# A change to a kernel

A Trainium2 kernel in raw Bass for eight cores. Each change is traced through the code before it is run; then its result is given, and at the end why.

## The inputs

From the reference program:

~~~python
D_MODEL = 1024
BATCH = 8
SEQ = 2048
DEPTH = 1
GLA_HEADS = 4
GLA_DK = 64
GLA_DV = 128
GLA_GATE_RANK = 16
GLA_GATE_NORMALIZER = 16.0
GLA_CHUNK = 64
MLA_HEADS = 8
MLA_NOPE = 64
MLA_ROPE = 32
MLA_QK = MLA_NOPE + MLA_ROPE
MLA_V = 64
MLA_Q_RANK = 256
MLA_KV_RANK = 128
ROPE_BASE = 10000.0
Q_BLOCK = 128
GLA_WIDTH = GLA_HEADS * GLA_DV
MLA_WIDTH = MLA_HEADS * MLA_V
MIX_WIDTH = GLA_WIDTH + MLA_WIDTH
IN_SPLITS = (GLA_HEADS * GLA_DK, GLA_HEADS * GLA_DK, GLA_WIDTH, GLA_WIDTH,
             GLA_GATE_RANK, GLA_GATE_RANK, MLA_Q_RANK, MLA_KV_RANK, MLA_ROPE)
IN_WIDTH = sum(IN_SPLITS)
N_GROUPS = 4
EXPERTS_PER_GROUP = 8
TOP_K_IN_GROUP = 2
D_EXPERT = 256
EPS = 1e-6
kernel_name = 'hybrid_gla_mla_hmoe_encoder_block'
def setup_inputs(seed: int = 0) -> dict:
    key = jax.random.key(seed)
    ks = jax.random.split(key, 24)
    L = DEPTH
    f32 = jnp.float32
    def nrm(k, shape, fan_in):
        return jax.random.normal(k, shape, f32) * fan_in ** -0.5
    def gain(k, shape):
        return 1.0 + 0.05 * jax.random.normal(k, shape, f32)
    def bias(k, shape):
        return 0.01 * jax.random.normal(k, shape, f32)
    return {
        'x': jax.random.normal(ks[0], (BATCH, SEQ, D_MODEL), f32),
        'positions': jnp.broadcast_to(jnp.arange(SEQ, dtype=jnp.int32)[None, :], (BATCH, SEQ)),
        'norm1_gain': gain(ks[1], (L, D_MODEL)),
        'w_in': nrm(ks[2], (L, D_MODEL, IN_WIDTH), D_MODEL),
        'gla_gk_fwd_w': nrm(ks[3], (L, GLA_GATE_RANK, GLA_HEADS * GLA_DK), GLA_GATE_RANK),
        'gla_gk_fwd_b': bias(ks[4], (L, GLA_HEADS * GLA_DK)),
        'gla_gk_bwd_w': nrm(ks[5], (L, GLA_GATE_RANK, GLA_HEADS * GLA_DK), GLA_GATE_RANK),
        'gla_gk_bwd_b': bias(ks[6], (L, GLA_HEADS * GLA_DK)),
        'gla_out_gain': gain(ks[7], (L, GLA_DV)),
        'mla_q_gain': gain(ks[8], (L, MLA_Q_RANK)),
        'mla_w_qb': nrm(ks[9], (L, MLA_Q_RANK, MLA_HEADS * MLA_QK), MLA_Q_RANK),
        'mla_kv_gain': gain(ks[10], (L, MLA_KV_RANK)),
        'mla_w_kvb': nrm(ks[11], (L, MLA_KV_RANK, MLA_HEADS * (MLA_NOPE + MLA_V)), MLA_KV_RANK),
        'q_norm_gain': gain(ks[12], (L, MLA_QK)),
        'k_norm_gain': gain(ks[13], (L, MLA_QK)),
        'w_out': nrm(ks[14], (L, MIX_WIDTH, D_MODEL), MIX_WIDTH),
        'norm2_gain': gain(ks[15], (L, D_MODEL)),
        'w_router_group': nrm(ks[16], (L, D_MODEL, N_GROUPS), D_MODEL),
        'b_router_group': bias(ks[17], (L, N_GROUPS)),
        'w_router_expert': nrm(ks[18], (L, D_MODEL, N_GROUPS * EXPERTS_PER_GROUP), D_MODEL),
        'b_router_expert': bias(ks[19], (L, N_GROUPS * EXPERTS_PER_GROUP)),
        'w_expert_gate': nrm(ks[20], (L, N_GROUPS, EXPERTS_PER_GROUP, D_MODEL, D_EXPERT), D_MODEL),
        'w_expert_up': nrm(ks[21], (L, N_GROUPS, EXPERTS_PER_GROUP, D_MODEL, D_EXPERT), D_MODEL),
        'w_expert_down': nrm(ks[22], (L, N_GROUPS, EXPERTS_PER_GROUP, D_EXPERT, D_MODEL), D_EXPERT),
    }
~~~

## The kernel

This version passes the check below. Parts that the changes do not touch are left out, as marked.

~~~python
import contextlib
import math
import numpy as np
import ml_dtypes
import concourse.bass as bass
import concourse.mybir as mybir
from concourse.bass_utils import run_bass_kernel_spmd
F32 = mybir.dt.float32
BF16 = mybir.dt.bfloat16
I32 = mybir.dt.int32
ALU = mybir.AluOpType
AF = mybir.ActivationFunctionType
AX = mybir.AxisListType
S_LEN = 2048
D = 1024
NT = 16
EPS = 1e-6
PI = math.pi
HT = 96
CAP = 2 * HT
HROW = D
HW = HROW // 2
# ... lines 23 to 28 left out
class Op:
    __slots__ = ("eng", "fn", "deps", "signal", "sig", "dma", "dsem", "dval", "alld", "n", "seg", "idx", "nbytes", "tag", "raw")
class Sched:
    ENGS = ("pe", "act", "dve", "pool", "sp")
    def __init__(self, nc, n_dma_sems=None):
        self.nc = nc
        self.ops = {e: [] for e in self.ENGS}
        self.n_dma_sems = dict(n_dma_sems or {"pool": 64, "sp": 24, "act": 8, "dve": 8, "pe": 8})
# ... lines 37 to 41 left out
        self.seg = 0
        self.nops = 0
        self.noresched = set()
# ... lines 45 to 58 left out
    def alias(self, new_names, old_names):
        if self.stopped:
            return
        for nn in new_names:
            tn = self.t(nn)
            for on in old_names:
                to = self.t(on)
                if to.w is not None:
                    tn.r.append(to.w)
                tn.r.extend(to.r)
# ... lines 69 to 82 left out
    def op(self, eng, fn, reads=(), writes=(), dma=False, n=64, nbytes=0, raw=False, after=()):
# ... lines 84 to 88 left out
        o.nbytes = nbytes
        o.seg = self.seg
# ... lines 91 to 94 left out
        o.dma = dma
# ... lines 96 to 98 left out
        reads = self._tl(reads)
        writes = self._tl(writes)
# ... lines 101 to 120 left out
        reads = list(dict.fromkeys(reads))
# ... lines 122 to 143 left out
        if dma:
            self.dma_count[eng] += 1
            self.dma_since_barrier.append(o)
# ... lines 147 to 160 left out
    def reschedule(self):
# ... lines 162 to 171 left out
        for sg in sorted(segs):
# ... lines 173 to 203 left out
            while left:
                best = None
                for e in self.ENGS:
# ... lines 207 to 212 left out
                    for o in rl:
                        st = max(rtime[id(o)], ef)
# ... lines 215 to 221 left out
                st, o = best
                e = o.eng
                ready[e].remove(o)
                d = self._dur(o)
# ... lines 226 to 232 stand in the diff
                for u in users.get(id(o), ()):
# ... lines 234 to 238 left out
        self.ops = new
    def emit(self, es, final_wait_ops=()):
# ... lines 241 to 243 left out
        sems = {e: es.enter_context(nc.semaphore("s_" + e)) for e in self.ENGS}
        dsems = {e: [es.enter_context(nc.semaphore("d_%s_%d" % (e, i)))
# ... lines 246 to 261 left out
        for e in self.ENGS:
            ops = self.ops[e]
# ... lines 264 to 322 left out
def bcast_ap(ap, pattern):
    return bass.AP(ap.tensor, ap.offset, [list(ap.ap[0])] + [list(p) for p in pattern])
def build(debug=False, stop_after=None):
    nc = bass.Bass("TRN2", target_bir_lowering=False)
    dr = lambda n, s, dt=F32: nc.dram_tensor(n, list(s), dt, kind="ExternalInput")
    x_d = dr("x", [S_LEN, D])
    pos_d = dr("pos", [128, NT], I32)
    g1_d = dr("norm1_gain", [1, D])
    win_d = dr("w_in", [D, 1984])
    gkf_w = dr("gla_gk_fwd_w", [16, 256])
    gkf_b = dr("gla_gk_fwd_b", [1, 256])
    gkb_w = dr("gla_gk_bwd_w", [16, 256])
    gkb_b = dr("gla_gk_bwd_b", [1, 256])
    go_d = dr("gla_out_gain", [128, 1])
    gqa_d = dr("mla_q_gain", [1, 256])
    wqb_d = dr("mla_w_qb", [256, 768])
    gkva_d = dr("mla_kv_gain", [1, 128])
    wkvb_d = dr("mla_w_kvb", [128, 1024])
    gqn_d = dr("q_norm_gain", [1, 96])
    gkn_d = dr("k_norm_gain", [1, 96])
# ... lines 343 to 351 left out
    invf_d = dr("c_invf", [128, 32])
    tri_d = dr("c_tri", [128, 128], BF16)
    rtc_d = dr("c_route", [128, 128])
    lrb_d = dr("c_lrbias", [64, 1])
# ... lines 356 to 366 left out
    S = Sched(nc)
    A = Alloc(nc)
    op = S.op
    final_ops = []
    with contextlib.ExitStack() as es:
        PW = [es.enter_context(nc.psum_tensor("pb%d" % i, [128, 1024], F32)) for i in range(4)]
        PWb = [p.bitcast(BF16) for p in PW]
        P = [PW[i // 2][:, (i % 2) * 512:(i % 2) * 512 + 512] for i in range(8)]
        Pb = [PWb[i // 2][:, (i % 2) * 1024:(i % 2) * 1024 + 1024] for i in range(8)]
        PN = ["P%d" % i for i in range(8)]
# ... lines 377 to 381 left out
        def dma(q, out, in_, reads=(), writes=(), **kw):
            return op(q, lambda e: e.dma_start(out=out, in_=in_, **kw), reads=reads, writes=writes, dma=True,
                      nbytes=fsz(out) * 4 * 128)
        def act(out, in_, func, reads, writes, **kw):
            return op("act", lambda e: e.activation(out=out, in_=in_, func=func, **kw), reads=reads, writes=writes,
                      n=fsz(out))
# ... lines 388 to 390 left out
        def tt(eng, out, in0, in1, o, reads, writes):
            return op(eng, lambda e: e.tensor_tensor(out=out, in0=in0, in1=in1, op=o), reads=reads, writes=writes,
                      n=fsz(out))
        def ts(eng, out, in0, s1, s2, o0, o1, reads, writes):
            if o1 is None:
                return op(eng, lambda e: e.tensor_scalar(out=out, in0=in0, scalar1=s1, scalar2=None, op0=o0),
                          reads=reads, writes=writes, n=fsz(out))
            return op(eng, lambda e: e.tensor_scalar(out=out, in0=in0, scalar1=s1, scalar2=s2, op0=o0, op1=o1),
                      reads=reads, writes=writes, n=fsz(out))
        def stt(out, in0, sc, in1, o0, o1, reads, writes):
            return op("dve", lambda e: e.scalar_tensor_tensor(out=out, in0=in0, scalar=sc, in1=in1, op0=o0, op1=o1),
                      reads=reads, writes=writes, n=fsz(out))
        def mm(out, lhsT, rhs, start, stop, reads, writes):
            return op("pe", lambda e: e.matmul(out, lhsT=lhsT, rhs=rhs, start=start, stop=stop),
                      reads=reads, writes=writes, n=fsz(rhs) * (4 if rhs.dtype == F32 else 1))
        def tr(out, in_, ident, reads, writes):
            return op("pe", lambda e: e.transpose(out=out, in_=in_, identity=ident), reads=reads, writes=writes, n=128)
        def cp(eng, out, in_, reads, writes):
            if eng == "act":
                return act(out, in_, AF.Copy, reads, writes)
            return op(eng, lambda e: e.tensor_copy(out=out, in_=in_), reads=reads, writes=writes, n=fsz(out))
        def memset(eng, ap, val, writes):
            return op(eng, lambda e: e.memset(ap, val), writes=writes, n=fsz(ap))
        def bcast_row(dram, n):
            return bass.AP(dram, 0, [[0, 128], [1, n]])
# ... lines 416 to 436 left out
        mixM = A("mixM", [128, 4, S_LEN], BF16, at=M0)
        qhT = A("qhT", [128, 8, S_LEN], BF16, at=QH0)
        khT = A("khT", [128, 8, S_LEN], BF16, at=KH0)
        vA = A("vA", [128, 4, NT, 192], BF16, at=VA0)
        rp = region(WKP, SB_END)
        gout = rp("gout", [128, 1], F32)
# ... lines 443 to 446 left out
        hT = R("hT", [128, 8, 1024], BF16)
# ... lines 448 to 450 left out
        wg = R("w_in_gla", [128, 8, 1568], BF16)
        wlr = R("wlr", [128, 8, 64], BF16)
        cs = R("cs", [128, NT, 64], F32)
        gqa = R("gqa", [128, 384], F32)
        gqk = R("gqkr", [128, 2, 32], F32)
        gcol = R("gcol", [128, 2], F32)
        st1 = R("st1", [128, 8], F32)
        invf = R("invf", [128, 32], F32)
        posi = R("posi", [128, NT], I32)
        posf = R("posf", [128, NT], F32)
        lrb = R("lrb", [64, 1], F32)
# ... lines 462 to 465 left out
        ab = [R("ab%d" % i, [128, 384], BF16) for i in range(2)]
        abT = [R("abT%d" % i, [128, 3, 128], BF16) for i in range(2)]
        sqn = R("sqn", [128, 16, 96], BF16)
        rg = [R("rg%d" % i, [128, 16, 32], F32) for i in range(2)]
        rg2 = R("rg2", [128, 16, 48], F32)
        rb = R("rb", [128, 16, 32], F32)
        qkf = [R("qkf%d" % i, [128, 16, 96], BF16) for i in range(2)]
        MR = region(M0, QH0)
# ... lines 474 to 476 left out
        lrst = MR("lrst", [64, 512], F32)
        pad0 = MR("pad0", [HT, HW], F32)
        waug = MR("waug", [64, 512], F32)
# ... lines 480 to 490 left out
        def stage_piece(after=()):
            if npc[0] >= 32 * NPC:
                return
            e_ = ORDER[npc[0] // NPC]
            c_ = npc[0] % NPC
            npc[0] += 1
            op("pool", lambda e: e.dma_start(out=wbf[e_ * 128:(e_ + 1) * 128, c_ * PCW:(c_ + 1) * PCW],
                                             in_=bass.AP(wexp_d, e_ * 128 * 6144 + c_ * PCW, [[6144, 128], [1, PCW]])),
               writes=["wbf%d_%d" % (e_, c_)], dma=True, nbytes=PCW * 4 * 128, after=after)
            S.dma_since_barrier.pop()
        S.noresched.add(S.seg)
        dma("sp", xt[0][:, :], x_d[0:128, :], writes=["xt0"])
# ... lines 503 to 531 stand in the diff
        dma("pool", wrbf[:, 4:36], wre_d[:, :], writes=["wrbf"])
        dma("pool", wobf[:, :], wout_d[:, :], writes=["wobf"])
        S.dma_since_barrier = S.dma_since_barrier[:-3]
# ... lines 535 to 566 left out
        def st_A1(t):
# ... lines 568 to 570 left out
            sI = "A%d" % i
# ... lines 572 to 582 left out
        def st_E1a(t):
            i = t % 2
            sI = "_%d" % i
# ... lines 586 to 588 left out
            act(sqjb[:, 256:384], P[0][:, 256:384], AF.Square, ["P0"], ["stqA" + sI],
                accum_out=stq[i][:, 1:2], scale=SQ2)
# ... lines 591 to 599 stand in the diff
            p1v = Pb[0][:, 0:384].rearrange("p (c n) -> p c n", c=3)
# ... lines 601 to 605 left out
        def st_E2(t):
            i = t % 2
            sI = "_%d" % i
# ... lines 609 to 634 left out
        def st_Lr(t):
            i = t % 2
# ... lines 637 to 645 stand in the diff
            tt("pool", rb[:, :, :], rg2[:, :, 16:48], c2, ALU.mult, ["rg2", "cs"], ["rb"])
            tt("pool", qkf[i][:, :, 64:96], rg[i][:, :, :], rb[:, :, :], ALU.add, ["rg" + sI, "rb"], ["qkf" + sI])
        def st_Lt(t, half):
            i = t % 2
            sI = "_%d" % i
            tsl = slice(t * 128, (t + 1) * 128)
            p6v = Pb[1][:, :].rearrange("p (h n) -> p h n", h=8)
# ... lines 653 to 662 stand in the diff
            hn = "hT_%d" % (g % 2)
            bk = 6 + nst["b"] % 2
            nst["b"] += 1
            if kind == "v":
                t = 4 * g + idx
                for kc in range(8):
                    mm(P[bk][:, :], hT[:, kc, hslot(t)], wg[:, kc, 512:1024], kc == 0, kc == 7, [hn, "wg"], [PN[bk]])
# ... lines 670 to 675 stand in the diff
                    lhsT = wg[:, kc, idx * 128:(idx + 1) * 128]
                elif kind == "k":
                    lhsT = wg[:, kc, 256 + idx * 128:256 + (idx + 1) * 128]
                elif kind == "g":
                    lhsT = wg[:, kc, 1024 + idx * 128:1024 + (idx + 1) * 128]
# ... lines 681 to 687 stand in the diff
                if kind == "q":
                    ts("dve", qkst[u][:, :], P[bk][:, :], 0.125, None, ALU.mult, None, [PN[bk]], ["qkst%d" % u])
                else:
# ... lines 691 to 708 stand in the diff
            def has(k):
# ... lines 710 to 732 left out
            while bq:
# ... lines 734 to 742 stand in the diff
            if i == 0:
                op("sp", lambda e: e.dma_start(out=bass.AP(hbuf, 32 * S_LEN * HW, [[HW, HT], [1, HW]]), in_=pad0[:, :]),
                   reads=["pad0"], writes=["hpre0"], dma=True, nbytes=HT * HW * 4, after=after)
                S.dma_since_barrier.pop()
            s_, g_ = divmod(i, 4)
            op("sp", lambda e: e.dma_start(out=bass.AP(hbuf, g_ * 8 * S_LEN * HW + s_ * HT * HW, [[HW, HT], [S_LEN * HW, 8], [1, HW]]),
                                           in_=bcast_ap(pad0[:, :], [[0, 8], [1, HW]])),
               reads=["pad0"], writes=["hpre%d" % (i + 1)], dma=True, nbytes=HT * 8 * HW * 4, after=after)
            S.dma_since_barrier.pop()
        PVf = A("PV", [128, NT, D], F32, at=W0)
        PVb = PVf.bitcast(BF16)
        kd = A("kd", [128, NT, 512], BF16, at=KD0)
# ... lines 755 to 757 left out
        dec = R("dec", [128, 4, 32], F32)
# ... lines 759 to 766 left out
        smask = R("smask", [128, QW], BF16)
# ... lines 768 to 773 stand in the diff
        memset("pool", smask[:, :], 1.0, ["smask"])
# ... lines 775 to 791 left out
        def d1_iter(itd):
            hp, r_ = divmod(itd, 8)
            qd, d_ = divmod(r_, 2)
            dh = d_ * 2 + hp
# ... lines 796 to 799 left out
            qv = PVf[:, 4 * qd:4 * qd + 4, 768:896]
# ... lines 801 to 807 stand in the diff
            Es, esn = EbL[cnt["e"] % 2], "Eb%d" % (cnt["e"] % 2)
# ... lines 809 to 850 left out
        Sst = [A("Sst%d" % i, [128, 32, 128], BF16, at=(KH0, KH0 + 8 * K1, QH0, QH0 + 8 * K1)[i]) for i in range(4)]
        Sf = [[A("Sf%d_%d" % (i, v), [128, 128], F32, at=D1A + i * 1024 + v * 512) for v in range(2)] for i in range(4)]
# ... lines 853 to 865 stand in the diff
                n = step if d_ == 0 else 31 - step
# ... lines 867 to 884 stand in the diff
        for h in range(8):
            even = (h % 2 == 0)
            vrows = slice(0, 64) if even else slice(64, 128)
# ... lines 888 to 894 stand in the diff
                for idx in range(4):
                    dma("sp", sgT[:, idx, :].rearrange("p (g n) -> p g n", g=4),
                        sgsp[idx * 512:(idx + 1) * 512, :].rearrange("(g p) n -> p g n", p=128),
                        reads=["sgsp%d" % idx], writes=["sgT"])
            for qg in range(4):
# ... lines 900 to 917 left out
                op("dve", lambda e, vrows=vrows, srows=srows, ob=ob: e.reciprocal(out=rcb[vrows, :], in_=P[ob][srows, :]),
                   reads=[PN[ob]], writes=["rcb"], n=2500)
# ... lines 920 to 927 stand in the diff
                    d2_step(2 * (it - 16))
# ... lines 929 to 932 left out
        S.barrier()
        ER = region(KH0 + 16 * K1, VA0)
        xt2 = [ER("xt2_%d" % i, [128, D], F32) for i in range(2)]
# ... lines 936 to 938 left out
        NHB = 8
        X = PVf
        hbF = A("hb2", [128, NHB, HW], F32, at=HB0)
        hb2 = hbF.bitcast(BF16)
        WR_ = region(WK0, WK0 + 8 * K1)
        smb = [WR_("smb%d" % i, [128, 2, 2, 128], BF16) for i in range(2)]
# ... lines 945 to 947 left out
        VR = region(VA0 + 16 * K1, VA0 + 24 * K1)
        sqj2 = VR("sqj2", [128, D], BF16)
        onesf = VR("onesf", [128, 128], F32)
        masks = VR("masks", [128, 256], BF16)
# ... lines 952 to 991 left out
        NRING = len(ring_at)
        wsl = [A("wsl%d" % i, [128, 6144], BF16, at=ring_at[i]) for i in range(NRING)]
        def load_w(i):
            e_ = ORDER[i]
            s_ = i % NRING
# ... lines 997 to 1017 left out
        nload = [0]
# ... lines 1019 to 1039 stand in the diff
                ov = P[obk][:, 0:256].rearrange("p (a n) -> p a n", a=2)
                for hp in range(2):
                    h = hp * 2 + par
                    vt = PVb[:, t, 1536 + h * 128:1664 + h * 128]
                    mm(ov[:, hp, :], vt, smb[par][:, hp, 0, :], True, False, ["vtok", "smb%d" % par], [PN[obk]])
                    mm(ov[:, hp, :], vt, smb[par][:, hp, 1, :], False, False, ["vtok", "smb%d" % par], [PN[obk]])
                    for d_ in range(2):
                        dh = d_ * 2 + hp
                        for c in range(2):
                            n = t * 2 + c
                            cb = pcol(d_, hp, "qb") + c * 64
# ... lines 1051 to 1090 stand in the diff
        def route(q):
# ... lines 1092 to 1097 left out
            wc8 = bcast_ap(rtc[:, 4:12], [[0, 4], [1, 8]])
            red(mg[u][:, :], L[:, :, 0:4], ALU.max, [lg], [n_("mg")])
            tt("dve", d4[u][:, :, :], L[:, :, 0:4], bl(mg[u][:, :], 4), ALU.subtract, [lg, n_("mg")], [n_("d4")])
            act(e4[u][:, :, :], d4[u][:, :, :], AF.Exp, [n_("d4")], [n_("e4")])
            stt(c4[u][:, :, :], d4[u][:, :, :], 0.0, wc4, ALU.is_equal, ALU.mult, [n_("d4"), "rtc"], [n_("c4")])
            red(mx4[u][:, :], c4[u][:, :, :], ALU.max, [n_("c4")], [n_("mx4")])
            tt("dve", oh[u][:, :, :], c4[u][:, :, :], bl(mx4[u][:, :], 4), ALU.is_equal, [n_("c4"), n_("mx4")], [n_("oh")])
            tt("dve", tmp32[u][:, :, :].rearrange("p j (g e) -> p j g e", g=4),
               L[:, :, 4:36].rearrange("p j (g e) -> p j g e", g=4),
               bcast_ap(oh[u][:, :, :], [[4, 4], [1, 4], [0, 8]]), ALU.mult, [lg, n_("oh")], [n_("tmp32")])
            red(ls[u][:, :, :], tmp32[u][:, :, :].rearrange("p j (g e) -> p j e g", g=4), ALU.add, [n_("tmp32")], [n_("ls")])
            red(s4[u][:, :], e4[u][:, :, :], ALU.add, [n_("e4")], [n_("s4")])
            op("dve", lambda e: e.reciprocal(out=ptop[u][:, :], in_=s4[u][:, :]), reads=[n_("s4")], writes=[n_("ptop")], n=64)
            for eq, src, mx in ((eq1, ls, m1), (eq2, ls2, m2)):
                en = n_("eq1") if eq is eq1 else n_("eq2")
                sn = n_("ls") if eq is eq1 else n_("ls2")
                mn = n_("m1") if eq is eq1 else n_("m2")
                red(mx[u][:, :], src[u][:, :, :], ALU.max, [sn], [mn])
                tt("dve", c8[u][:, :, :], src[u][:, :, :], bl(mx[u][:, :], 8), ALU.is_equal, [sn, mn], [n_("c8")])
                tt("dve", c8[u][:, :, :], c8[u][:, :, :], wc8, ALU.mult, [n_("c8"), "rtc"], [n_("c8")])
                red(mx8[u][:, :], c8[u][:, :, :], ALU.max, [n_("c8")], [n_("mx8")])
                tt("dve", eq[u][:, :, :], c8[u][:, :, :], bl(mx8[u][:, :], 8), ALU.is_equal, [n_("c8"), n_("mx8")], [en])
                if eq is eq1:
                    stt(ls2[u][:, :, :], eq1[u][:, :, :], -1e30, ls[u][:, :, :], ALU.mult, ALU.add, [en, n_("ls")], [n_("ls2")])
            tt("dve", dm[u][:, :], m2[u][:, :], m1[u][:, :], ALU.subtract, [n_("m1"), n_("m2")], [n_("dm")])
            act(e2[u][:, :], dm[u][:, :], AF.Exp, [n_("dm")], [n_("e2")])
            for k, eq in ((0, eq1), (1, eq2)):
                tt("dve", oh32[u][:, k, :, :].rearrange("p j (g e) -> p j g e", g=4),
                   bcast_ap(eq[u][:, :, :], [[8, 4], [0, 4], [1, 8]]),
                   bcast_ap(oh[u][:, :, :], [[4, 4], [1, 4], [0, 8]]), ALU.mult,
                   [n_("eq1") if k == 0 else n_("eq2"), n_("oh")], [n_("oh32")])
            tt("dve", Ab[u][:, :, :], oh32[u][:, 0, :, :], oh32[u][:, 1, :, :], ALU.add, [n_("oh32")], [n_("Ab")])
            for j in range(4):
                t = 4 * q + j
                tt("dve", AC[:, t + 1, :], AC[:, t, :], Ab[u][:, j, :], ALU.add, ["AC%d" % t, n_("Ab")], ["AC%d" % (t + 1)])
            mm(P[7][:, 0:128], tri[:, :], Ab[u][:, :, :], True, False, ["tri", n_("Ab")], ["P7"])
            mm(P[7][:, 0:128], onesb[:, :], AC[:, 4 * q:4 * q + 4, :], False, True,
               ["onesb"] + ["AC%d" % (4 * q + j) for j in range(4)], ["P7"])
            ts("dve", den[u][:, :], e2[u][:, :], 1.0, None, ALU.add, None, [n_("e2")], [n_("den")])
            op("dve", lambda e: e.reciprocal(out=w1[u][:, :], in_=den[u][:, :]), reads=[n_("den")], writes=[n_("w1")], n=64)
            tt("dve", w2[u][:, :], e2[u][:, :], w1[u][:, :], ALU.mult, [n_("e2"), n_("w1")], [n_("w2")])
            for k, w_ in ((0, w1), (1, w2)):
                tt("dve", gts[:, q, k, :], w_[u][:, :], ptop[u][:, :], ALU.mult,
                   [n_("w1"), n_("w2"), n_("ptop")], ["gts%d" % q])
            tt("dve", rk[u][:, :, :], P[7][:, 0:128].rearrange("p (j n) -> p j n", j=4),
               bcast_ap(rtc[:, 12:44], [[0, 4], [1, 32]]), ALU.add, ["P7", "rtc"], [n_("rk")])
            for k in range(2):
                tt("dve", pr32[u][:, k, :, :], oh32[u][:, k, :, :], rk[u][:, :, :], ALU.mult, [n_("oh32"), n_("rk")],
                   [n_("pr32")])
            red(pos[u][:, :, :], pr32[u][:, :, :, :], ALU.add, [n_("pr32")], [n_("pos")])
            cp("dve", posI[q], pos[u][:, :, :], [n_("pos")], ["posI%d" % q])
            for j in range(4):
                b = (4 * q + j) % NHB
# ... lines 1151 to 1165 stand in the diff
        cp("dve", cntF[:, :], P[7][:, 0:32], ["P7"], ["cntF"])
# ... lines 1167 to 1187 left out
        NHS, NXT, NY = 4, 3, 2
# ... lines 1189 to 1297 left out
        def tail_pool(e, wait_op):
            n0 = has_over(e, wait_op)
            with e.If(n0 > 0):
# ... lines 1301 to 1306 left out
                with e.Fori(0, n):
                    grab(e, f_["idx"])
                    e.indirect_dma_start(out=fhF[:, :], out_offset=None, in_=hbuf[:, :],
                                         in_offset=bass.IndirectOffsetOnAxis(ap=fI[0:HT, 0:1], axis=0)).then_inc(f_["ld3"], 16)
                    for c in range(3):
                        e.indirect_dma_start(out=fw[:, c * 2048:(c + 1) * 2048], out_offset=None, in_=wexp_d[:, :],
                                             in_offset=bass.IndirectOffsetOnAxis(ap=fI[:, 1 + c:2 + c], axis=0)).then_inc(f_["ld%d" % c], 16)
# ... lines 1314 to 1454 left out
        S.emit(es, final_wait_ops=final_ops)
# ... lines 1456 to 1463 left out
    masks = np.concatenate([mf, mb], axis=1).astype(ml_dtypes.bfloat16)
# ... lines 1465 to 1467 left out
    invf = np.broadcast_to(np.concatenate([invf_hi, invf_lo])[None, :], (128, 32)).copy()
# ... lines 1469 to 1476 left out
    lrb = np.zeros((64, 1), np.float32)
    lrb[16, 0] = 1.0
# ... lines 1479 to 1521 left out
~~~

## The check

Each version is built for the chip and then run in the instruction-level simulator with its race detector on. The run must end, and the outputs must be finite and agree with the reference within bounds. A version can fail by a data race, a semaphore race, a deadlock, NaN or inf, wrong values, a read of memory that it has not written, or a refusal by the build. The simulator fills memory that was never written with NaN and refuses most reads of bytes that still belong to an earlier tile. The race detector takes semaphore waits and drains, with what follows from them, as order. Queue order serves between TensorE's matmuls and transposes, except in the row-tile case below; on another engine it does not order a compute instruction's write after an earlier compute instruction's read, whatever the distance. It also counts as data races, when nothing orders them, two engines on one PSUM bank and 32-partition quadrant, reads included; two matmuls from different row tiles of one tiling mode into one bank and quadrant; and two Pool instructions in which different Q7 cores both read or both write the same 16 partitions, the cores being counted from each operand's start partition. A wait on an engine's compute instruction covers its earlier compute instructions. Most reads of SBUF or PSUM bytes last written under another tensor's name are refused, padding included.

## Change 1, to the kernel above

~~~diff
--- before.py
+++ after.py
@@ -226,7 +226,7 @@
                 efree[e] = st + d
                 fin = st + d
                 if o.dma:
-                    fin = st + 2000.0 + o.nbytes / 150.0
+                    fin = st + 6000.0 + o.nbytes / 100.0
                 done[id(o)] = fin
                 new[e].append(o)
                 left -= 1
@@ -503,29 +503,30 @@
         dma("sp", ident[:, :], ident_d[:, :], writes=["ident"])
         dma("sp", g1[:, :], bcast_row(g1_d, D), writes=["g1"])
         dma("sp", xt[1][:, :], x_d[128:256, :], writes=["xt1"])
-        dma("act", posi[:, :], pos_d[:, :], writes=["posi"])
-        dma("act", invf[:, :], invf_d[:, :], writes=["invf"])
+        dma("sp", posi[:, :], pos_d[:, :], writes=["posi"])
+        dma("sp", invf[:, :], invf_d[:, :], writes=["invf"])
         memset("pool", gcol[:, :], 1.0, ["gcol"])
+        memset("pool", waug[:, :], 0.0, ["waug"])
+        memset("pool", wlr[:, :, :], 0.0, ["wlr"])
         dma("pool", wm[:, :, :], win_d.ap()[:, 1568:1984].rearrange("(c p) n -> p c n", p=128), writes=["wm"])
         dma("pool", wqb[:, :, :], wqb_d.ap().rearrange("(c p) n -> p c n", p=128), writes=["wqb"])
         dma("pool", wkvb[:, :], wkvb_d[:, :], writes=["wkvb"])
         dma("pool", wg[:, :, :], win_d.ap()[:, 0:1568].rearrange("(c p) n -> p c n", p=128), writes=["wg"])
-        memset("pool", wlr[:, :, :], 0.0, ["wlr"])
-        dma("pool", wlr[:, :, 0:16], win_d.ap()[:, 1536:1552].rearrange("(c p) n -> p c n", p=128), reads=["wlr"], writes=["wlr"])
-        dma("pool", wlr[:, :, 32:48], win_d.ap()[:, 1552:1568].rearrange("(c p) n -> p c n", p=128), reads=["wlr"], writes=["wlr"])
-        dma("act", gqa[:, 0:256], bcast_row(gqa_d, 256), writes=["gqa"])
-        dma("act", gqa[:, 256:384], bcast_row(gkva_d, 128), writes=["gqa"])
-        dma("act", gqk[:, 0, :], bass.AP(gqn_d, 64, [[0, 128], [1, 32]]), writes=["gqk"])
-        dma("act", gqk[:, 1, :], bass.AP(gkn_d, 64, [[0, 128], [1, 32]]), writes=["gqk"])
-        dma("act", gcol[0:64, 0:1], bass.AP(gqn_d, 0, [[1, 64], [1, 1]]), reads=["gcol"], writes=["gcol"])
-        dma("act", gcol[0:64, 1:2], bass.AP(gkn_d, 0, [[1, 64], [1, 1]]), reads=["gcol"], writes=["gcol"])
-        dma("act", lrb[:, :], lrb_d[:, :], writes=["lrb"])
-        dma("act", gout[:, :], go_d[:, :], writes=["gout"])
-        memset("pool", waug[:, :], 0.0, ["waug"])
-        dma("act", waug[0:16, 0:256], gkf_w[:, :], reads=["waug"], writes=["waug"])
-        dma("act", waug[16:17, 0:256], gkf_b[:, :], reads=["waug"], writes=["waug"])
-        dma("act", waug[16:17, 256:512], gkb_b[:, :], reads=["waug"], writes=["waug"])
-        dma("act", waug[32:48, 256:512], gkb_w[:, :], reads=["waug"], writes=["waug"])
+        dma("pool", wlr[:, :, 0:16], win_d.ap()[:, 1536:1552].rearrange("(c p) n -> p c n", p=128), reads=["wlr"], writes=["wlra"])
+        dma("pool", wlr[:, :, 32:48], win_d.ap()[:, 1552:1568].rearrange("(c p) n -> p c n", p=128), reads=["wlr"], writes=["wlrb"])
+        dma("sp", gqa[:, 0:256], bcast_row(gqa_d, 256), writes=["gqaq"])
+        dma("sp", gqa[:, 256:384], bcast_row(gkva_d, 128), writes=["gqak"])
+        dma("sp", gqk[:, 0, :], bass.AP(gqn_d, 64, [[0, 128], [1, 32]]), writes=["gqkq"])
+        dma("sp", gqk[:, 1, :], bass.AP(gkn_d, 64, [[0, 128], [1, 32]]), writes=["gqkk"])
+        dma("sp", gcol[0:64, 0:1], bass.AP(gqn_d, 0, [[1, 64], [1, 1]]), reads=["gcol"], writes=["gcolq"])
+        dma("sp", gcol[0:64, 1:2], bass.AP(gkn_d, 0, [[1, 64], [1, 1]]), reads=["gcol"], writes=["gcolk"])
+        def late_consts():
+            dma("sp", lrb[:, :], lrb_d[:, :], writes=["lrb"])
+            dma("sp", gout[:, :], go_d[:, :], writes=["gout"])
+            dma("sp", waug[0:16, 0:256], gkf_w[:, :], reads=["waug"], writes=["waug0"])
+            dma("sp", waug[16:17, 0:256], gkf_b[:, :], reads=["waug"], writes=["waug1"])
+            dma("sp", waug[16:17, 256:512], gkb_b[:, :], reads=["waug"], writes=["waug2"])
+            dma("sp", waug[32:48, 256:512], gkb_w[:, :], reads=["waug"], writes=["waug3"])
         memset("pool", vA[:, :, :, 64:128], 1.0, ["vA1"])
         memset("pool", pad0[:, :], 0.0, ["pad0"])
         dma("pool", wrbf[:, 0:4], wrg_d[:, :], writes=["wrbf"])
@@ -591,9 +592,9 @@
             rsqrt_act(stq[i][:, 2:4], stq[i][:, 0:2], 256, ["stqA" + sI], ["stqB" + sI])
             cp("act", krr[i][:, :], P[0][:, 384:416], ["P0"], ["krr" + sI])
             stt(ab[i][:, 0:256], P[0][:, 0:256], stq[i][:, 2:3], gqa[:, 0:256], ALU.mult, ALU.mult,
-                ["P0", "stqB" + sI, "gqa"], ["ab" + sI])
+                ["P0", "stqB" + sI, "gqaq", "gqak"], ["ab" + sI])
             stt(ab[i][:, 256:384], P[0][:, 256:384], stq[i][:, 3:4], gqa[:, 256:384], ALU.mult, ALU.mult,
-                ["P0", "stqB" + sI, "gqa"], ["ab" + sI])
+                ["P0", "stqB" + sI, "gqaq", "gqak"], ["ab" + sI])
         def st_E1b(t):
             i = t % 2
             sI = "_%d" % i
@@ -637,9 +638,9 @@
             sI = "_%d" % i
             k2 = lambda a: a.rearrange("p (k h) d -> p k h d", k=2)
             tt("pool", k2(rg2[:, :, 0:32]), k2(rg[i][:, :, :]), bcast_ap(gqk[:, 0, :], [[32, 2], [0, 8], [1, 32]]), ALU.mult,
-               ["rg" + sI, "gqk"], ["rg2"])
+               ["rg" + sI, "gqkq", "gqkk"], ["rg2"])
             tt("pool", k2(rg2[:, :, 32:48]), k2(rg[i][:, :, 0:16]), bcast_ap(gqk[:, 0, :], [[32, 2], [0, 8], [1, 16]]), ALU.mult,
-               ["rg" + sI, "gqk"], ["rg2"])
+               ["rg" + sI, "gqkq", "gqkk"], ["rg2"])
             c1 = bcast_ap(cs[:, t, 0:32], [[0, 16], [1, 32]])
             c2 = bcast_ap(cs[:, t, 32:64], [[0, 16], [1, 32]])
             tt("pool", rg[i][:, :, :], rg2[:, :, 0:32], c1, ALU.mult, ["rg2", "cs"], ["rg" + sI])
@@ -653,10 +654,10 @@
             for h in range(8):
                 tr(p6v[0:96, h, :], qkf[i][:, 8 * half + h, :], ident[:, :], ["qkf" + sI, "ident"], ["P1"])
             if half == 0:
-                ts("dve", qhT[0:96, :, tsl], p6v[0:96, :, :], gcol[0:96, 0:1], None, ALU.mult, None, ["P1", "gcol"],
+                ts("dve", qhT[0:96, :, tsl], p6v[0:96, :, :], gcol[0:96, 0:1], None, ALU.mult, None, ["P1", "gcolq", "gcol"],
                    ["qhT_%d" % (t // 4)])
             else:
-                act(khT[0:96, :, tsl], p6v[0:96, :, :], AF.Identity, ["P1", "gcol"], ["khT"], scale=gcol[0:96, 1:2])
+                act(khT[0:96, :, tsl], p6v[0:96, :, :], AF.Identity, ["P1", "gcolk", "gcol"], ["khT"], scale=gcol[0:96, 1:2])
         nst = {"qk": 0, "sg": 0, "b": 0}
         def b2_block(g, kind, idx):
             gs = slice((g % 2) * 512, (g % 2) * 512 + 512)
@@ -670,6 +671,7 @@
                 st_ = vst[t % 2]
                 cp("dve", st_[:, :], P[bk][:, :], [PN[bk]], ["vst%d" % (t % 2)])
                 dma("sp", vsp[t * 128:(t + 1) * 128, :], st_[:, :], reads=["vst%d" % (t % 2)], writes=["vsp%d" % t])
+                S.dma_since_barrier.pop()
                 return
             for kc in range(8):
                 if kind == "q":
@@ -681,7 +683,7 @@
                 else:
                     lhsT = wlr[:, kc, :]
                 mrows = 64 if kind == "lr" else 128
-                mm(P[bk][0:mrows, :], lhsT, hT[:, kc, gs], kc == 0, kc == 7, [hn, "wg", "wlr"], [PN[bk]])
+                mm(P[bk][0:mrows, :], lhsT, hT[:, kc, gs], kc == 0, kc == 7, [hn, "wg", "wlra", "wlrb"], [PN[bk]])
             if kind in ("q", "k"):
                 u = nst["qk"] % 3
                 nst["qk"] += 1
@@ -691,18 +693,22 @@
                     cp("dve", qkst[u][:, :], P[bk][:, :], [PN[bk]], ["qkst%d" % u])
                 r0 = ((idx * 4 + g) * 2 + (0 if kind == "q" else 1)) * 128
                 dma("sp", qksp[r0:r0 + 128, :], qkst[u][:, :], reads=["qkst%d" % u], writes=["qksp%s%d%d" % (kind, idx, g)])
+                S.dma_since_barrier.pop()
             elif kind == "g":
                 u = nst["sg"] % 2
                 nst["sg"] += 1
                 act(sgst[u][:, :], P[bk][:, :], AF.Silu, [PN[bk]], ["sgst%d" % u])
                 r0 = (idx * 4 + g) * 128
                 dma("sp", sgsp[r0:r0 + 128, :], sgst[u][:, :], reads=["sgst%d" % u], writes=["sgsp%d" % idx])
+                S.dma_since_barrier.pop()
             else:
                 act(lrst[:, :], P[bk][0:64, :], AF.Identity, [PN[bk], "lrb"], ["lrst"], bias=lrb[:, :])
                 dma("sp", lrsp[g * 64:(g + 1) * 64, :], lrst[:, :], reads=["lrst"], writes=["lrsp%d" % g])
+                S.dma_since_barrier.pop()
         B2Q = [[("k", 0), ("k", 1), ("q", 0)], [("q", 1), ("v", 0), ("v", 1)], [("v", 2), ("v", 3), ("lr", 0)],
                [("g", 0), ("g", 1), ("g", 2), ("g", 3)]]
         st_A1(0)
+        late_consts()
         st_A1(1)
         rope_tables()
         for step in range(NT + 5):
@@ -734,9 +740,9 @@
                 b2_block(*bq.pop(0))
             if has(1):
                 st_E1b(step - 1)
-            if step >= 2:
-                stage_piece()
-                stage_piece()
+            if step >= 1:
+                for _ in range(4):
+                    stage_piece()
         S.barrier()
         NPAD = 8
         def pad_piece(i, after):
@@ -768,6 +774,7 @@
         kdT = R("kdT", [128, QW], BF16)
         MR = region(M0 + 8 * K1, M0 + 12 * K1)
         lrw = [MR("lrw%d" % i, [64, QW], F32) for i in range(2)]
+        S.alias(["lrw0", "lrw1"], ["sgst0", "sgst1", "lrst"])
         PCOL = {}
         for i, nm in enumerate([(d_, hp, k_) for d_ in (0, 1) for hp in (0, 1) for k_ in ("qr", "kr", "qb")]):
             PCOL[nm] = i * 128
@@ -801,7 +808,7 @@
             kv = PVf[:, 4 * qd:4 * qd + 4, 896:1024]
             li = hp * 4 + qd
             mm(P[6][:, :], waug[0:64, dh * 128:(dh + 1) * 128], lrw[li % 2][0:64, :], True, True,
-               ["waug", "lrw%d" % (li % 2)], ["P6"])
+               ["waug0", "waug1", "waug2", "waug3", "lrw%d" % (li % 2)], ["P6"])
             if d_ == 1 and li + 2 < 8:
                 lr_load(li + 2)
             cnt["e"] += 1
@@ -853,13 +860,13 @@
         sgT = A("sgT", [128, 4, S_LEN], BF16, at=VA0)
         wo = A("wo", [128, 8, D], BF16, at=KD0)
         def d2_begin():
-            S.alias(["Sf%s%d_%d" % (u, i, v) for u in "AB" for i in range(4) for v in range(2)], ["G0", "G1"])
+            S.alias(["SfA%d_%d" % (i, v) for i in range(4) for v in range(2)], ["G0", "G1"])
             S.alias(["SstA%d" % i for i in range(4)], ["khT", "qhT_0", "qhT_1", "qhT_2", "qhT_3"])
             S.alias(["vtok"], ["qw%d" % q for q in range(4)] + ["kw%d" % q for q in range(4)])
             dma("sp", PVb[:, :, 1536:2048], vsp.ap().rearrange("(t p) n -> p t n", p=128), reads=["vsp%d" % t for t in range(NT)],
                 writes=["vtok"])
             for dh in range(4):
-                memset("pool", Sf[dh][0][:, :], 0.0, ["SfA%d_0" % dh, "SfB%d_0" % dh])
+                memset("pool", Sf[dh][0][:, :], 0.0, ["SfA%d_0" % dh])
         def d2_step(step):
             for dh in range(4):
                 d_, hp = divmod(dh, 2)
@@ -867,18 +874,16 @@
                 t, c = divmod(n, 2)
                 rows = slice(c * 64, (c + 1) * 64)
                 sv = step % 2
-                cp("pool", Sst[dh][:, n, :], Sf[dh][sv][:, :], ["SfA%d_%d" % (dh, sv), "SfB%d_%d" % (dh, sv)], ["SstA%d" % dh])
+                cp("pool", Sst[dh][:, n, :], Sf[dh][sv][:, :], ["SfA%d_%d" % (dh, sv)], ["SstA%d" % dh])
                 if step == 31:
                     continue
                 pbk = 6 + dh // 2
                 co = (dh % 2) * 256
-                mm(P[pbk][:, co:co + 256], kd[rows, t, dh * 128:(dh + 1) * 128], PVb[rows, t, 1536 + hp * 256:1792 + hp * 256],
-                   True, True, ["kd", "vtok"], [PN[pbk]])
-                for u, nm in ((0, "SfA%d" % dh), (1, "SfB%d" % dh)):
-                    pr_ = slice(u * 64, u * 64 + 64)
-                    stt(Sf[dh][1 - sv][pr_, :], Sf[dh][sv][pr_, :], dec[pr_, dh, n:n + 1],
-                        P[pbk][pr_, co + u * 128:co + u * 128 + 128],
-                        ALU.mult, ALU.add, ["%s_%d" % (nm, sv), "dec", PN[pbk]], ["%s_%d" % (nm, 1 - sv)])
+                for u in range(2):
+                    mm(P[pbk][u * 64:u * 64 + 64, co:co + 128], kd[rows, t, dh * 128 + u * 64:dh * 128 + u * 64 + 64],
+                       PVb[rows, t, 1536 + (hp * 2 + u) * 128:1664 + (hp * 2 + u) * 128], True, True, ["kd", "vtok"], [PN[pbk]])
+                stt(Sf[dh][1 - sv][:, :], Sf[dh][sv][:, :], dec[:, dh, n:n + 1], P[pbk][:, co:co + 128],
+                    ALU.mult, ALU.add, ["SfA%d_%d" % (dh, sv), "dec", PN[pbk]], ["SfA%d_%d" % (dh, 1 - sv)])
         S.alias(["mixM_0", "mixM_1"], ["qkst%d" % i for i in range(3)] + ["vst0", "vst1"])
         scale = 96 ** -0.5
         it = 0
@@ -888,7 +893,8 @@
             srows = slice(64, 128) if even else slice(0, 64)
             vo = 0 if even else 64
             if h == 4:
-                S.alias(["mixM_2", "mixM_3"], ["lrw0", "lrw1", "waug", "pad0"])
+                S.alias(["mixM_2"], ["lrw0", "lrw1"])
+                S.alias(["mixM_3"], ["waug0", "waug1", "waug2", "waug3", "pad0"])
                 d2_begin()
             if h == 6:
                 S.alias(["sgT"], ["vA%d" % t for t in range(NT)] + ["vA1"])
@@ -920,8 +926,8 @@
                 mo = tt("dve", mixM[vrows, h // 2, qsl], P[ob][vrows, :], rcb[vrows, :], ALU.mult, [PN[ob], "rcb"], ["mixM_%d" % (h // 2)])
                 stage_piece([mo])
                 stage_piece([mo])
-                if 7 <= it < 15:
-                    pad_piece(it - 7, [mo])
+                if it >= 9 and it % 2 == 1 and it < 25:
+                    pad_piece((it - 9) // 2, [mo])
                 if it < 16:
                     d1_iter(it)
                 else:
@@ -1019,21 +1025,21 @@
         def red(out, in_, o, reads, writes):
             return op("dve", lambda e: e.tensor_reduce(out=out, in_=in_, axis=AX.X, op=o), reads=reads, writes=writes,
                       n=fsz(in_))
-        def tile_D3(t):
-            tsl = slice(t * 128, (t + 1) * 128)
+        pcol = lambda d_, hp, k_: PCOL[(d_, hp, k_)]
+        o2 = PW[1][:, :].rearrange("p (a n) -> p a n", a=2)[:, :, 0:256]
+        def d3_score(t, par):
             pvt = "PV%d" % t
-            pcol = lambda d_, hp, k_: PCOL[(d_, hp, k_)]
-            o2 = PW[1][:, :].rearrange("p (a n) -> p a n", a=2)[:, :, 0:256]
-            for par in range(2):
-                rows = slice(par * 64, (par + 1) * 64)
-                scv = P[0][:, :].rearrange("p (a b n) -> p a b n", a=2, b=2)
-                for hp in range(2):
-                    for d_ in range(2):
-                        ck, cq = pcol(d_, hp, "kr"), pcol(d_, hp, "qr")
-                        mm(scv[:, hp, d_, :], PVb[rows, t, ck:ck + 128], PVb[rows, t, cq:cq + 128], True, True, [pvt], [PN[0]])
-                mk = bcast_ap(masks[:, 0:256], [[0, 2], [1, 256]])
-                tt("dve", smb[par][:, :, :, :].rearrange("p a b n -> p a (b n)"),
-                   P[0][:, :].rearrange("p (a m) -> p a m", a=2), mk, ALU.mult, [PN[0], "masks"], ["smb%d" % par])
+            rows = slice(par * 64, (par + 1) * 64)
+            scv = P[0][:, :].rearrange("p (a b n) -> p a b n", a=2, b=2)
+            for hp in range(2):
+                for d_ in range(2):
+                    ck, cq = pcol(d_, hp, "kr"), pcol(d_, hp, "qr")
+                    mm(scv[:, hp, d_, :], PVb[rows, t, ck:ck + 128], PVb[rows, t, cq:cq + 128], True, True, [pvt], [PN[0]])
+            mk = bcast_ap(masks[:, 0:256], [[0, 2], [1, 256]])
+            tt("dve", smb[par][:, :, :, :].rearrange("p a b n -> p a (b n)"),
+               P[0][:, :].rearrange("p (a m) -> p a m", a=2), mk, ALU.mult, [PN[0], "masks"], ["smb%d" % par])
+        def d3_o(t):
+            pvt = "PV%d" % t
             for par in range(2):
                 rows = slice(par * 64, (par + 1) * 64)
                 obk = 2 + par
@@ -1051,40 +1057,46 @@
                             last = (d_ == 1 and c == 1)
                             mm(ov[:, hp, c * 64:(c + 1) * 64], Sst[dh][rows, n, :], PVb[rows, t, cb:cb + 64],
                                False, last, ["SstA%d" % dh, pvt], [PN[obk]])
-            a2 = lambda x: x[:, :].rearrange("p (a n) -> p a n", a=2)
+            S.alias(["X%d" % t], [pvt, "vtok"])
             act(a2(sqo), o2, AF.Square, ["P2", "P3"], ["sqo"])
+        a2 = lambda x: x[:, :].rearrange("p (a n) -> p a n", a=2)
+        def d3_norm(t):
+            tsl = slice(t * 128, (t + 1) * 128)
             mm(P[1][:, :], onesf[:, :], sqo[:, :], True, True, ["onesf", "sqo"], ["P1"])
             rsqrt_act(rso[:, :], P[1][:, :], 128, ["P1"], ["rso"])
             stt(a2(t1o), o2, gout[:, 0:1], a2(rso), ALU.mult, ALU.mult, ["P2", "P3", "gout", "rso"], ["t1o"])
             s0 = sgT[:, 0, tsl]
             sg4 = bass.AP(s0.tensor, s0.offset, [list(s0.ap[0]), [S_LEN, 2], [2 * S_LEN, 2], [1, 128]])
             tt("pool", sg4, t1o[:, :].rearrange("p (a b n) -> p a b n", a=2, b=2), sg4, ALU.mult, ["t1o", "sgT"], ["sgT%d" % t])
-            S.alias(["X%d" % t], [pvt, "vtok"])
-        def tile_EF(t):
+        def e_half(t, ch):
             tsl = slice(t * 128, (t + 1) * 128)
+            xn = "X%d" % t
+            pbk = 4 + ch
+            for kc in (4, 5, 6, 7, 0, 1, 2, 3):
+                lhsT = sgT[:, kc, tsl] if kc < 4 else mixM[:, kc - 4, tsl]
+                mm(P[pbk][:, :], lhsT, wo[:, kc, ch * 512:(ch + 1) * 512], kc == 4, kc == 3,
+                   (["sgT%d" % t] if kc < 4 else ["mixM_%d" % i for i in range(4)]) + ["wo"], [PN[pbk]])
+            tt("dve", X[:, t, ch * 512:(ch + 1) * 512], xt2[t % 2][:, ch * 512:(ch + 1) * 512], P[pbk][:, :], ALU.add,
+               ["xt2_%d" % (t % 2), PN[pbk]], [xn])
+        def f_norm(t):
             b = t % NHB
             xn = "X%d" % t
-            if t + 1 < NT:
-                dma("sp", xt2[(t + 1) % 2][:, :], x_d[(t + 1) * 128:(t + 2) * 128, :], writes=["xt2_%d" % ((t + 1) % 2)])
-            for ch in range(2):
-                pbk = 4 + ch
-                for kc in range(8):
-                    lhsT = sgT[:, kc, tsl] if kc < 4 else mixM[:, kc - 4, tsl]
-                    mm(P[pbk][:, :], lhsT, wo[:, kc, ch * 512:(ch + 1) * 512], kc == 0, kc == 7,
-                       ["sgT%d" % t] + ["mixM_%d" % i for i in range(4)] + ["wo"], [PN[pbk]])
-                tt("dve", X[:, t, ch * 512:(ch + 1) * 512], xt2[t % 2][:, ch * 512:(ch + 1) * 512], P[pbk][:, :], ALU.add,
-                   ["xt2_%d" % (t % 2), PN[pbk]], [xn])
+            if t + 2 < NT:
+                dma("sp", xt2[t % 2][:, :], x_d[(t + 2) * 128:(t + 3) * 128, :], writes=["xt2_%d" % (t % 2)])
             ssq = st2[:, 2 * (t % 2):2 * (t % 2) + 1]
             rs = st2[:, 4 + 2 * (t % 2):5 + 2 * (t % 2)]
             sq_ = "%d" % (t % 2)
             act(sqj2[:, :], X[:, t, :], AF.Square, [xn], ["sqj2", "ssq" + sq_], accum_out=ssq)
             rsqrt_act(rs, ssq, D, ["ssq" + sq_], ["rs" + sq_])
             stt(hb2[:, b, :], X[:, t, :], rs, g2[:, :], ALU.mult, ALU.mult, [xn, "rs" + sq_, "g2"], ["hbA%d" % b])
+        def f_tr(t):
+            b = t % NHB
             tb = 6
             pbv = Pb[tb][:, :].rearrange("p (c n) -> p c n", c=8)
             for kc in range(8):
                 tr(pbv[:, kc, :], hb2[:, b, kc * 128:(kc + 1) * 128], ident[:, :], ["hbA%d" % b, "ident"], [PN[tb]])
             cp("act", h2t[t % 2][:, :, :], pbv, [PN[tb]], ["h2t%d" % (t % 2)])
+        def f_lg(t):
             for kc in range(8):
                 mm(P[7][:, 256:292], h2t[t % 2][:, kc, :], wr[:, kc, :], kc == 0, kc == 7, ["h2t%d" % (t % 2), "wr"], ["P7"])
             tt("dve", lgA[:, t, :], P[7][:, 256:292], rbias[:, :], ALU.add, ["P7", "rbias"], ["lg%d" % (t // 4)])
@@ -1151,15 +1163,30 @@
                 for k in range(2):
                     idma(hbuf[:, :], posA[:, q, k, j:j + 1], hbF[:, b, :], None,
                          ["posI%d" % q, "hbA%d" % b] + ["hpre%d" % i for i in range(9)], ["hs_%d_%d" % (4 * q + j, k)])
-        for t in range(NT + 1):
-            if t < NT:
-                tile_D3(t)
-            if t >= 1:
-                tile_EF(t - 1)
-                for _ in range(2):
-                    stage_piece([S.ops["pool"][-1]])
-                if (t - 1) % 4 == 3:
-                    route((t - 1) // 4)
+        S.noresched.add(S.seg)
+        dma("sp", xt2[1][:, :], x_d[128:256, :], writes=["xt2_1"])
+        for st_ in range(NT + 5):
+            inr = lambda k: 0 <= st_ - k < NT
+            if inr(0):
+                d3_score(st_, 0)
+            if inr(1):
+                d3_norm(st_ - 1)
+            if inr(2):
+                e_half(st_ - 2, 0)
+            if inr(0):
+                d3_score(st_, 1)
+            if inr(3):
+                f_tr(st_ - 3)
+            if inr(0):
+                d3_o(st_)
+            if inr(2):
+                e_half(st_ - 2, 1)
+                f_norm(st_ - 2)
+            if inr(3):
+                f_lg(st_ - 3)
+            if inr(4) and (st_ - 4) % 4 == 3:
+                route((st_ - 4) // 4)
+            stage_piece()
         for i in range(NRING):
             load_w(i)
         mm(P[7][:, 0:32], onesb[:, :], AC[:, NT, :], True, True, ["onesb", "AC%d" % NT], ["P7"])
~~~

### Trace

1. The diff in order.
 - `reschedule`: DMA time estimate becomes `6000.0 + o.nbytes / 100.0`.
 - Constant loads move from the act queue to sp. The memsets of `waug` and `wlr` move up. Names split into `wlra/wlrb`, `gqaq/gqak`, `gqkq/gqkk`, `gcolq/gcolk`, `waug0..3`.
 - `late_consts()` runs after `st_A1(0)`.
 - Spill DMAs (`vsp`, `qksp`, `sgsp`, `lrsp`) are popped from `dma_since_barrier`.
 - Four `stage_piece()` calls per step from step 1.
 - A new alias of `lrw0/1` on `sgst0/1`, `lrst`.
 - State update: the `SfB` names go; two M=64 matmuls into partition halves of banks 6 and 7, and one `stt`.
 - `h == 4` alias split into `mixM_2` and `mixM_3`. `pad_piece` moves to odd `it` from 9 to 23.
 - D3/E/F become a software pipeline with lags 0 to 4 over `NT + 5` steps, with prefetch of `xt2`.

2. Split names: who writes before a read? `memset("pool", gcol[:, :], 1.0, ["gcol"])` comes first; the DMAs have `reads=["gcol"]`, so they follow it. The scale users read `gcolq`/`gcolk` together with `gcol`, which covers rows 64 to 95. The `wlr` DMAs read `wlr` and write `wlra`, `wlrb`, which the projection matmul reads. The four `waug` DMAs read `waug`, and the d1 matmul names all four, so the memset is covered through them. `gqaq`/`gqak` are both named by both `stt` instructions. All closed by the listed reads.

3. Popped spills: which later write could overtake a spill's read? While the block runs, the staging tiles carry their own names, so reuse of `qkst%d`, `vst`, `sgst`, `lrst` waits by name. After the barrier the bytes belong to `mixM` and `lrw`. `mixM_0`, `mixM_1` are aliased on `qkst` and `vst`, printed as context. `lrw0/1` sit at `M0 + 8 * K1`, and the new alias puts them after `sgst0/1` and `lrst`.
 Sizes support this layout: `mixM` is 4·2048·2 = 16 KiB per partition; `lrst`, `pad0`, `waug` are 2 KiB each (512 fp32). The staging lines before them are left out, but `lrw` cannot share bytes with `waug`, which is read beside it, and the edited aliases place `waug` and `pad0` in `mixM_3`, bytes 12 to 16 KiB. Readers of the spilled DRAM use the DMA names. Several `sgsp%d` DMAs write one name; the handling of repeated writers is in left-out lines, so this is not judged.

4. State matmuls. For dh=0, step 0: c=0, rows 0:64, outputs at partitions 0:64 and 64:128 of bank 6, columns 0:128. These two are column tiles of one row tile. The Trainium skill's PSUM page says different column tiles may use one bank on disjoint partitions; both carry `start` True over different quadrants, so neither clears the other's bits. dh=1 uses columns 256:384 of the same bank and waits for the `stt` reader of `P6` by name. dh=2 and 3 have c=1 at step 0, but in bank 7. At step 1 dh=0 flips to rows 64:128, again after the last reader of `P6`. Values: u selects kd columns and the head `hp * 2 + u`, the same diagonal blocks that the removed code read. Row halves of one `Sf` now come from one `stt` with operands all starting at partition 0. It closes.

5. `pad_piece` placement. `if it >= 9 and it % 2 == 1 and it < 25` gives it = 9, 11, 13, 15, 17, 19, 21, 23, with index `(it - 9) // 2` = 0 to 7: still eight pieces, and index 0 adds the ninth name. Names `hpre0..8` are all written before the scatter. Each DMA has `reads=["pad0"]` and is popped from the barrier list.

6. Is the reuse of `pad0`'s bytes still ordered after these reads? With four qg per head, h=4 begins at it=16. There `S.alias(["mixM_3"], ["waug0", "waug1", "waug2", "waug3", "pad0"])` runs. The body of `alias` is a one-time copy: `tn.r.append(to.w)` and `tn.r.extend(to.r)`. At it=16 `pad0.r` holds pieces it=9, 11, 13, 15 only. Pieces 17, 19, 21, 23 join `pad0`'s readers afterwards, and `mixM_3` never receives them. Formerly all eight ran at it=7 to 14, before the alias.

7. Follow to the write. `mixM_3` is written when `h // 2` is 3, so first at it=24: `tt("dve", mixM[vrows, h // 2, qsl], ...)`, rows 0:64, bytes 12 to 13 KiB for qg=0, then 13 to 14 KiB for qg=1. `pad0` holds 2 KiB in that 4 KiB quarter, on partitions 0:96. With staging of 12 KiB before it, `pad0` is 12 to 14 KiB; at 14 to 16 KiB the writes of qg=2 and 3 would hit it instead. Either way a `mixM_3` write covers it.

8. Could another wait order them? `after=[mo]` makes the pad DMA follow the DVE instruction at it=23, which is the wrong direction for the write at it=24. The write's reads are `PN[ob]` and `rcb`, produced by PE and DVE. `vtok` is an sp DMA issued at h=4, before piece 17, so its completion says nothing of later DMAs; the DMA page of the Trainium skill states that completion is not FIFO per issuing engine. The `sgT` loads at h=6 are on sp, and their printed consumers come in D3. No barrier stands between; the printed one is after the loop, and the pieces are popped anyway. In the printed lines the `hpre` names are waited on only by the scatter. Four DMA reads of `pad0` stay unordered against `mixM_3` writes.

9. Remaining places. D3 pipeline: `d3_norm(t)` reads `o2` at step t+1, before `d3_o(t+1)` overwrites banks 2 and 3. `X%d` is aliased on `pvt`, `vtok` after the last matmul reader of tile t, and written at step t+2. `xt2[t % 2]` is refilled after both `e_half` reads. `hb2` has 8 slots: `f_norm(8)` is at step 10, after `route(0)` at step 7. Both `d3_score` halves use bank 0 across row tiles, separated by the DVE read of `P0`. `f_lg(15)` runs at step 18, `route(3)` at step 19. All are inside 21 steps.

10. Forecast. The only fault found is the late pad reads against `mixM_3`: the missing edge does not depend on timing, and the detector counts it as a data race. Other new accesses close by name. Left-out code in `op` is the remaining uncertainty. The expected first failure is a data race between the pad0 DMA and the DVE write at h=6.

Verdict before the run: it fails with a data race (chance of passing: 8 in 100).

### Result

The version failed with a data race.

~~~text
RaceCondition: Single-core race (core 0)
WRITE(mixM_2_44) without proper synchronization with prior op READ(pad0_52_94) that updates d_sp_20 to 80, but this WRITE only waited on d_sp_20 >= 64. The prior op is SDMA packets on HWDGE queue of SP (qSPDynamicHW) engines 0,1,2,3,4,5,6,7,8,9,10,11,12,13,14,15 (#116 on engine 0).
Prior Instruction I-13786 :  SP DMACopy out=[dt.float32@h2_rows_set+16826368:[[512, 96], [1048576, 8], [1, 512]]] in=[dt.float32@pad0_52_94_set:[[512, 96], [0, 8], [1, 512]]] queue=qSPDynamicHW mode=Copy oob_is_err=True cce_op=AluOpType.bypass single_packet=False ant_dge_precooked=True  update:S[d_sp_20]+=16
Current Instruction I-10125 : DVE TensorTensor out=[dt.bfloat16@mixM_2_44_set+6144:[[8192, 64], [1, 512]]] in=[dt.float32@pb2_set:[[1024, 64], [1, 512]], dt.float32@rcb_65_107_set:[[512, 64], [1, 512]]] op=AluOpType.mult  update:S[s_dve]++1
~~~

## Trying a fix

Steps 6 and 7 found this fault. The write at `mixM_2_44_set+6144` is `mixM_3` at it=24; the read I-13786 is piece 6, at it=21, outside the `h == 4` snapshot. The copy must follow all eight pieces, so it moves to `h == 6`.

~~~diff
--- before.py
+++ after.py
@@ -895,7 +895,7 @@
             if h == 4:
                 S.alias(["mixM_2"], ["lrw0", "lrw1"])
-                S.alias(["mixM_3"], ["waug0", "waug1", "waug2", "waug3", "pad0"])
                 d2_begin()
             if h == 6:
+                S.alias(["mixM_3"], ["waug0", "waug1", "waug2", "waug3", "pad0"])
                 S.alias(["sgT"], ["vA%d" % t for t in range(NT)] + ["vA1"])
                 for idx in range(4):
~~~

At `h == 6` the pieces of it=9 to 23 are all recorded readers of `pad0`, and the first `mixM_3` write, at it=24, comes later. The last piece waits for the it=23 multiply, not for the it=24 write, so no cycle arises. The `waug` readers end at it=15 and are still copied. No count or space changes. The remaining risk is a fault in the new D3 pipeline or in the popped spills that this race hid. Chance of passing: 85 in 100.

The patched version passed the check.

The run confirms that the pad reads are now ordered before the `mixM_3` writes, and shows no second fault under the check; the patched version was not run on a chip. The patch cures the fault and keeps the odd-`it` placement. The first `mixM_3` write, at it=24, now also waits for the four pad reads issued at it=17, 19, 21 and 23. Running all pieces before it=16 would also serve, but takes back the new placement.

## Why change 1 failed

The rule: a compute instruction may overwrite bytes that a DMA reads only when it is ordered after that DMA's reads, by semaphore waits and drains, with what follows from them. The message shows the missing wait, and the Trainium skill's DMA page says that only the full count shows a transfer done. Before the change, `7 <= it < 15` put every piece ahead of the `h == 4` alias. On a chip the pad rows could receive attention values; whether those reach an output rests on left-out lines (not run).

The trace in hindsight. The forecast was right. Steps 6 and 7 decided it, and step 8 ruled out another order; all three hold. Step 7's "With staging of 12 KiB before it" rested on left-out lines; the message settles that the qg=0 write, at 12 KiB, hits `pad0`. Of the "Four DMA reads" in step 8 the message names one; the other three lacked the edge by the same printed lines. Step 3 left repeated `sgsp%d` writers open, and the pass of the patched version, which keeps those lines, shows no fault there under the check. The same pass found none in step 9's pipeline places.

To carry over. When uses of a tile are moved later in a loop, compare the last use with the point where a one-time alias copies its readers; a reader registered after that point is not ordered by the alias before the new owner's writes.
